# A change to a kernel

A Trainium2 kernel in Tile. Each change is traced through the code before it is run; then its result is given, and at the end why.

## The inputs

From the reference program:

~~~python
D_MODEL = 1024
BATCH = 1
SEQ = 1024
DEPTH = 2
MEM_TOKENS = 256
N_MIXERS = 2
MIX_WIDTH = 2 * D_MODEL
XATTN_WIDTH = MIX_WIDTH // 4
TOKEN_WIDTH = MIX_WIDTH - XATTN_WIDTH
XATTN_HEADS = 4
XATTN_HEAD_DIM = XATTN_WIDTH // XATTN_HEADS
S5_GROUP = 16
S5_STATE = 64
S5_GROUPS = TOKEN_WIDTH // S5_GROUP
GDN_HEAD_DIM = 128
GDN_V_HEADS = TOKEN_WIDTH // GDN_HEAD_DIM
GDN_QK_HEADS = GDN_V_HEADS // 2
GDN_QK_WIDTH = GDN_QK_HEADS * GDN_HEAD_DIM
CONV_WIDTH = 4
CHUNK = 64
NORM_EPS = 1e-6
S5_IN = 2 * TOKEN_WIDTH + 2 * XATTN_WIDTH
GDN_IN = 2 * GDN_QK_WIDTH + TOKEN_WIDTH + 2 * GDN_V_HEADS + TOKEN_WIDTH + 2 * XATTN_WIDTH
kernel_name = "hybrid_s5_gdn_xattn_trunk"
_first_inputs = setup_inputs
_narrow_inputs = setup_inputs
~~~

The reference program's inputs, by name, type and shape:

~~~text
x: float32 [1, 1024, 1024]
mem: float32 [1, 256, 1024]
norm_w: float32 [2, 1024]
w_out: float32 [2, 2048, 1024]
mem_norm_w: float32 [2, 1024]
w_mem_kv: float32 [2, 1024, 1024]
s5_w_in: float32 [1, 1024, 4096]
s5_lambda_re: float32 [1, 96, 64]
s5_lambda_im: float32 [1, 96, 64]
s5_log_step: float32 [1, 96]
s5_b_re: float32 [1, 96, 64, 16]
s5_b_im: float32 [1, 96, 64, 16]
s5_c_re: float32 [1, 96, 16, 64]
s5_c_im: float32 [1, 96, 16, 64]
s5_d: float32 [1, 1536]
s5_w_glu: float32 [1, 1536, 1536]
s5_b_glu: float32 [1, 1536]
gdn_w_in: float32 [1, 1024, 5656]
gdn_conv_w: float32 [1, 4, 3072]
gdn_a_log: float32 [1, 12]
gdn_dt_bias: float32 [1, 12]
gdn_norm_w: float32 [1, 128]
final_norm_w: float32 [1024]
~~~

## The kernel

This version passes the check below. Parts that the changes do not touch are left out, as marked.

~~~python
import math
from contextlib import ExitStack
from functools import partial
from itertools import cycle
import concourse.bass as bass
import concourse.tile as tile
from concourse import mybir
from concourse._compat import with_exitstack
from concourse.masks import make_identity
F32 = mybir.dt.float32
F32R = mybir.dt.float32r
I32 = mybir.dt.int32
AF = mybir.ActivationFunctionType
ALU = mybir.AluOpType
MUL, ADD, SUB = ALU.mult, ALU.add, ALU.subtract
AX = mybir.AxisListType.X
PSUM = bass.MemoryType.PSUM
# ... lines 18 to 20 left out
L = 1024
KD = 8
TAU = 8
NG = 96
def drain(steps):
    while True:
        try:
            next(steps)
        except StopIteration as e:
            return e.value
class Ordered:
    def __init__(self, tc, eng):
        self.tc, self.eng, self.on = tc, eng, False
    def pin(self, ins):
        return self.tc.keep_in_program_order(ins) if self.on else ins
    def matmul(self, *a, **kw):
        return self.pin(self.eng.matmul(*a, **kw))
    def transpose(self, *a, **kw):
        return self.pin(self.eng.transpose(*a, **kw))
class Kern:
    def __init__(self, tc, A, out):
        self.tc, self.nc, self.A, self.out = tc, tc.nc, A, out
        self.v, self.act, self.pe, self.pool = self.nc.vector, self.nc.scalar, Ordered(tc, self.nc.tensor), self.nc.gpsimd
        self.n = 0
    def tl(self, pool, shape, name, dt=F32, bufs=None):
        kw = {"bufs": bufs} if bufs else {}
        return pool.tile(list(shape), dt, name=name, tag=name, **kw)
    def once(self, pool, shape, name, dt=F32):
        self.n += 1
        return pool.tile(list(shape), dt, name=f"{name}_{self.n}", bufs=1)
    def dma(self, out, in_):
        self.nc.sync.dma_start(out=out, in_=in_)
    def tt(self, out, a, b, op, eng=None):
        (eng or self.v).tensor_tensor(out=out, in0=a, in1=b, op=op)
# ... lines 55 to 59 left out
    def stt(self, out, a, s, b, op0, op1):
        self.v.scalar_tensor_tensor(out=out, in0=a, scalar=s, in1=b, op0=op0, op1=op1)
    def split(self, src, hi, lo, eng=None):
# ... lines 63 to 77 left out
        for _ in range(3):
# ... lines 79 to 86 left out
        mm(ps, lhsT=wh, rhs=rh, start=start, stop=False)
        mm(ps, lhsT=wh, rhs=rl, start=False, stop=False)
        mm(ps, lhsT=wl, rhs=rh, start=False, stop=stop)
    def weight(self, src, cols=128, nk=8):
        ring = next(self.rings)
        raw = ring.tile([128, nk, cols], F32, name="wraw", tag="wraw")
        hi = ring.tile([128, nk, cols], F32R, name="whi", tag="whi")
        lo = ring.tile([128, nk, cols], F32R, name="wlo", tag="wlo")
        with self.tc.high_priority(offset=self.ahead):
# ... lines 96 to 98 left out
    def project(self, pieces, rhs, n=512, m=128):
        return drain(self.project_by_k(pieces, rhs, n, m))
    def project_by_k(self, pieces, rhs, n=512, m=128):
        at = (lambda c, k, s: rhs[k][c][:, s]) if isinstance(rhs, list) else (lambda c, k, s: rhs[c][:, k, s])
        toks = rhs[0][0].shape[1] if isinstance(rhs, list) else rhs[0].shape[2]
        nh = toks // n
        ps = [self.pp.tile([128, n], F32, name="pp", tag="pp") for _ in range(nh)]
        K = sum(p.shape[1] for p in pieces)
        k = 0
        for p in pieces:
            hi, lo = self.weight(p, cols=p.shape[2], nk=p.shape[1])
            for j in range(p.shape[1]):
                yield
                for h in range(nh):
                    s = slice(h * n, h * n + n)
                    self.mm3(ps[h][0:m], (hi[:, j], lo[:, j]), (at(0, k, s), at(1, k, s)),
                             k == 0, k == K - 1)
                k += 1
        return ps
    def constants(self, cp):
# ... lines 119 to 127 left out
        self.late = []
        for nm, shape in (("mnw", (128, 2, 8)), ("nw", (128, 2, 8)), ("fnw", (128, 8)),
                          ("s5_d", (16, 96)), ("b_glu", (128, 12)), ("conv_w", (128, 24, 4)),
                          ("gnw", (128, 1))):
            t = self.once(cp, shape, nm)
            if nm not in ("mnw", "nw"):
                self.late.append((t, nm))
            setattr(self, nm, t)
    def square_sum(self, wp, acc, x, first, bufs=2, eng=None):
# ... lines 137 to 145 left out
    def rstd_cols(self, wp, acc, nch, name):
        nt = acc.shape[1] // 128
        ss = self.pa.tile([128, 512], F32, name="ps_a", tag="ps_a")
# ... lines 149 to 154 left out
    def on_partitions(self, wp, cols, name):
        out = []
        nt = cols.shape[1]
        for t0 in range(0, nt, 4):
            n = min(4, nt - t0)
            rb = self.pa.tile([128, 512], F32, name="ps_a", tag="ps_a")
# ... lines 161 to 164 left out
            out.append(rb[:, 0:128 * n])
        return out
    def rows_to(self, dst, halves):
        o = 0
        for r in halves:
            self.act.copy(dst[:, o:o + r.shape[1]], r)
            o += r.shape[1]
    def weighted(self, x, w, hi, lo):
        self.act.activation(hi, x, AF.Copy, scale=w)
        self.stt(lo, x, w, hi.bitcast(F32), MUL, SUB)
    def memory_inputs(self, wp):
        mt = self.memT = self.once(wp, (128, 8, 256), "memT")
        with self.tc.high_priority(offset=5000):
            self.dma(self.mnw, self.A["mnw"])
            self.act.copy(self.once(wp, (128, 1), "table"), self.ones[:, 0:1])
            for k in range(0, 8, 2):
                self.dma(mt[:, k:k + 2], self.A["memT"][k:k + 2].rearrange("k p t -> p k t"))
    def memory_norm(self, wp):
        acc = self.once(wp, (128, 256), "macc")
# ... lines 184 to 190 left out
        self.mrow = self.once(wp, (128, 256), "mrow")
        self.rows_to(self.mrow, self.on_partitions(wp, mcol, "mn"))
    def memory(self, layer, wp):
        mt = self.memT
        hh, hl = self.tl(wp, (128, 8, 256), "mh", F32R), self.tl(wp, (128, 8, 256), "ml", F32R)
        for k in range(8):
            self.weighted(mt[:, k], self.mnw[:, layer, k:k + 1], hh[:, k], hl[:, k])
        if layer == 0:
            self.memory_norm(wp)
        for ct in range(8):
            ps, = self.project([self.A["w_kv"][layer, ct]], (hh, hl), n=256)
            t = self.tl(wp, (128, 256), "kvt", bufs=2)
            self.tt(t, ps, self.mrow, MUL)
            if ct >= 4:
                pt = self.pa.tile([128, 512], F32, name="ps_a", tag="ps_a")
                for b in range(2):
                    self.pe.transpose(pt[:, 128 * b:128 * b + 128], t[:, 128 * b:128 * b + 128], self.ident)
                t = self.tl(wp, (128, 256), "kvu", bufs=2)
                self.act.copy(t, pt[:, 0:256])
            self.dma(self.kvd[layer][ct], t)
    def scaled(self, out, ps, rb, fn=None):
        n = ps[0].shape[1]
        for i, p in enumerate(ps):
            s = slice(n * i, n * i + n)
            with self.tc.high_priority(offset=self.ahead):
                self.tt(out[:, s], p, rb[:, s], MUL)
        if fn is not None:
# ... lines 218 to 227 stand in the diff
        kv = []
        for o in (0, 4):
            raw = self.tl(ap, (128, 256), f"kvr{o}")
            self.dma(raw, self.kvd[layer][o + h])
            kv.append([self.tl(ap, (128, 256), f"kv{o}{i}", F32R) for i in "hl"])
            self.split(raw, *kv[-1])
        (kh, kl), (vh, vl) = kv
        q, sg = self.tl(ap, (128, 512), "q"), self.tl(ap, (128, 512), "sg")
        self.dma(q, self.qx[h][:, hs])
        self.dma(sg, self.gx[h][:, hs])
        qh, ql = self.tl(ap, (128, 512), "qh", F32R), self.tl(ap, (128, 512), "ql", F32R)
        self.split(q, qh, ql)
        pr = self.tl(ap, (128, 4, 256), "pr")
        mx, sm = self.tl(ap, (128, 4), "mx"), self.tl(ap, (128, 4), "sm")
        for t2 in range(2):
            sc = self.pa.tile([128, 2, 256], F32, name="ps_a", tag="ps_a")
            for j in range(2):
                t = 2 * t2 + j
                s = slice(128 * t, 128 * t + 128)
# ... lines 247 to 249 left out
            self.ts(m, m, -scale, MUL)
            for j in range(2):
                t = 2 * t2 + j
                self.act.activation(pr[:, t], sc[:, j], AF.Exp, bias=mx[:, t:t + 1], scale=scale,
# ... lines 254 to 257 left out
        yield
        ph, pl = self.tl(ap, (128, 2, 512), "ph", F32R), self.tl(ap, (128, 2, 512), "pl", F32R)
        for b in range(2):
            pt = self.pa.tile([128, 512], F32, name="ps_a", tag="ps_a")
            for t in range(4):
                self.pe.transpose(pt[:, 128 * t:128 * t + 128], pr[:, t, 128 * b:128 * b + 128], self.ident)
            self.act.copy(ph[:, b], pt)
            self.tt(pl[:, b], pt, ph[:, b].bitcast(F32), SUB)
        po = self.pa.tile([128, 512], F32, name="ps_a", tag="ps_a")
        for b in range(2):
            d = slice(128 * b, 128 * b + 128)
# ... lines 269 to 271 left out
        self.dma(dst[:, hs], yx)
        yield
    def s5_parameters(self, pool, tmp):
        nc, v, tt, ts, stt, A = self.nc, self.v, self.tt, self.ts, self.stt, self.A
        f = math.factorial
        def T(shape=(128, NG), dt=F32):
            return self.once(tmp, shape, "s5t", dt)
        def P(name, shape=(128, NG)):
            t = self.once(pool, shape, "s5" + name)
            setattr(self, "s5" + name, t)
            return t
        lr, li, ls = T(), T(), T()
        self.dma(lr, A["lam_re"])
        self.dma(li, A["lam_im"])
        self.dma(ls, A["log_step"].broadcast_to([128, NG]))
        sgn, nsgn = P("sgn", (128, 1)), P("nsgn", (128, 1))
# ... lines 288 to 290 left out
        def exp(x):
            xc, m, r, p, e = T(), T(), T(), T(), T(dt=I32)
# ... lines 293 to 295 left out
            ts(m, m, MAGIC, SUB)
            stt(r, m, -0.693359375, xc, MUL, ADD)
            stt(r, m, 2.12194440e-4, r, MUL, ADD)
            ts(p, r, 1.0 / 5040, MUL)
            for k in (720, 120, 24, 6, 2, 1):
                stt(p, p, 1.0 / k, r, ADD, MUL)
# ... lines 302 to 305 left out
            stt(p, x, lo, p, ALU.is_ge, MUL)
            return p
        dt = exp(ls)
        x, th, k, r = T(), T(), T(), T()
# ... lines 310 to 313 left out
        ts(k, k, MAGIC, SUB)
# ... lines 315 to 401 left out
        for nm, src in (("fh", fh), ("fe", e)):
            dst = P(nm, (128, 12, 4))
# ... lines 404 to 411 left out
    def s5_groups(self, wp, steps):
        def T(name, shape, bufs=None):
            return self.tl(wp, shape, name, F32, bufs)
        def load(ct):
            U[ct] = T("U", (128, 8, 128))
            self.dma(U[ct].rearrange("p g k -> p (g k)"), self.ud[ct].rearrange("t (h g) k -> (t h) (g k)", g=8))
# ... lines 418 to 446 left out
        slot = {0: [(scan, 1, 0)], 2: [(maps, 2, 0)], 5: [(out, 0), (load, 2), (inputs, 3)], 6: [(powers, 3, 0)],
                8: [(scan, 1, 1), (rotate, 2)], 11: [(maps, 2, 1), (response, 2)], 12: [(powers, 3, 1)]}
        for ct in range(-3, 12):
# ... lines 450 to 454 left out
        drain(steps)
    def s5_powers(self, ct, hf, wp, bc):
        tt = self.tt
        def T(name, shape, bufs=None):
# ... lines 459 to 465 left out
        def mt(t, k):
# ... lines 467 to 478 left out
        p1 = self.pa.tile([128, 4, 128], F32, name="ps_a", tag="ps_a")
# ... lines 480 to 483 left out
        p2 = self.pa.tile([128, 128], F32, name="ps_a", tag="ps_a")
# ... lines 485 to 490 left out
    def s5_rotations(self, ct, wp):
        act, tt = self.act, self.tt
        ke, E = self.tl(wp, (128, 4, 128), "ke", F32, 1), self.tl(wp, (128, 2, 4, 128), "E", F32, 1)
# ... lines 494 to 497 left out
        act.activation(rn, kf, AF.Copy, bias=MAGIC)
        self.stt(kf, rn, MAGIC, kf, SUB, SUB)
        tt(kf, kf, ke, SUB)
        act.activation(rn, kf, AF.Copy, bias=MAGIC)
# ... lines 502 to 504 left out
        act.activation(kf, kf, AF.Sin, scale=SC)
        act.activation(rn, rn, AF.Sin, bias=self.s5hp, scale=-SC)
        both = []
        for hf in range(2):
# ... lines 509 to 513 left out
    def s5_scan(self, ct, hf, wp, U, R, wb):
        v, act, pe, tt = self.v, self.act, self.pe, self.tt
        ga = 8 * ct + 4 * hf
        er, ei = R[:, 0], R[:, 1]
        def T(name, shape, bufs=None):
# ... lines 519 to 524 left out
        pv = self.pa.tile([128, 4, 128], F32, name="ps_a", tag="ps_a")
# ... lines 526 to 545 left out
        py = self.pa.tile([128, 4, 128], F32, name="ps_a", tag="ps_a")
# ... lines 547 to 554 left out
    def layer1(self):
        tc, A = self.tc, self.A
        P = partial(tc.tile_pool, reuse_waits="tile")
        with P(name="h1", bufs=1) as hp:
            h = self.hidden(hp)
            with P(name="s5p", bufs=1, side="right") as sp:
                with P(name="s5tmp", bufs=1, side="right") as tmp, P(name="mem", bufs=1, side="right") as mp:
# ... lines 562 to 564 left out
                    with P(name="ld1", bufs=1, side="right") as wp:
# ... lines 566 to 584 left out
                        for i in range(2):
                            drain(self.s5_input(i, h, wp))
# ... lines 587 to 591 left out
                        for i in range(2, 4):
                            drain(self.s5_input(i, h, wp))
                with P(name="s5w", bufs=2, side="right") as wp:
                    tiles = iter([partial(self.s5_input, i, h) for i in range(4, 12)] +
                                 [partial(self.s5_gate, i, h) for i in range(12)] +
                                 [partial(self.attention_input, i, h) for i in range(8)])
                    def steps():
                        for one in range(25):
                            yield from next(tiles)(wp)
# ... lines 601 to 616 left out
            with P(name="pj", bufs=2, side="right") as pw:
                todo = list(tiles)
                for i, one in enumerate(todo):
                    drain(one(pw))
# ... lines 621 to 626 left out
        for ct in range(12):
# ... lines 628 to 650 left out
        with P(name="yo", bufs=1, side="right") as yp, P(name="x1", bufs=1, side="right") as xp:
# ... lines 652 to 654 left out
            for half in range(2):
# ... lines 656 to 661 left out
                for ct in range(KD):
# ... lines 663 to 671 left out
                    self.stt(lo, per(x), w, hi.bitcast(F32), MUL, SUB)
# ... lines 673 to 684 left out
    def s5_input(self, i, h, wp):
        ps = yield from self.project_by_k([self.A["s5_w_in"][i]], h)
        t = self.tl(wp, (128, L), "pj")
        self.scaled(t, ps, h[2])
        self.dma(self.ud[i].rearrange("t c k -> c t k"), t.rearrange("c (t k) -> c t k", t=TAU))
    def s5_gate(self, i, h, wp):
        ps = yield from self.project_by_k([self.A["s5_w_in"][12 + i]], h)
        t = self.tl(wp, (128, L), "pj")
        self.scaled(t, ps, h[2], AF.Silu)
        self.dma(self.gate[i], t)
    def attention_input(self, i, h, wp):
        ps = yield from self.project_by_k([self.A["s5_w_in"][24 + i // 2 + 4 * (i % 2)]], h)
        t = self.tl(wp, (128, L), "pj")
        self.scaled(t, ps, h[2], AF.Silu if i % 2 else None)
        self.dma((self.gx if i % 2 else self.qx)[i // 2], t)
    def gdn_scalars(self, sp, wp, h):
        v, act, pe, tt, ts, stt, A = self.v, self.act, self.pe, self.tt, self.ts, self.stt, self.A
        def P(name):
            t = self.once(sp, (128, 8, 12), "g" + name)
            setattr(self, "g" + name, t)
            return t
        def T():
            return self.once(wp, (128, 8, 12), "gt")
        w2 = self.w_ab
        ps = [self.pp.tile([128, 512], F32, name="pp", tag="pp") for _ in range(2)]
        for k in range(KD):
            for i, p in enumerate(ps):
                s = slice(512 * i, 512 * i + 512)
# ... lines 713 to 717 left out
        ab, cross = self.once(wp, (24, L), "ab"), self.once(wp, (24, L), "ab")
        for i, p in enumerate(ps):
            s = slice(512 * i, 512 * i + 512)
            act.copy(cross[:, s], p[32:56])
            tt(ab[:, s], p[0:24], cross[:, s], ADD)
        tt(ab, ab, h[2][0:24], MUL)
        pt = self.pa.tile([128, 512], F32, name="ps_a", tag="ps_a")
        for c in range(8):
            pe.transpose(pt[:, 24 * c:24 * c + 24], ab[:, 128 * c:128 * c + 128], self.ident[0:24, 0:24])
        src = pt[:, 0:192].rearrange("p (c h) -> p c h", c=8)
        al, db = self.once(wp, (128, 12), "al"), self.once(wp, (128, 12), "db")
        self.dma(al, A["a_log"].broadcast_to([128, 12]))
        self.dma(db, A["dt_bias"].broadcast_to([128, 12]))
        def bc(t):
            return t.unsqueeze(1).broadcast_to([128, 8, 12])
        x, e, u, l, g = T(), T(), T(), T(), T()
        tt(x, src[:, :, 0:12], bc(db), ADD)
        act.activation(e, x, AF.Abs)
        act.activation(e, e, AF.Exp, scale=-1.0)
        act.activation(al, al, AF.Exp)
        ts(u, e, 1.0, ADD)
        act.activation(l, u, AF.Ln)
        stt(g, u, -1.0, e, ADD, SUB)
        v.reciprocal(out=u, in_=u)
        tt(g, g, u, MUL)
        tt(l, l, g, SUB)
        stt(x, x, 0.0, l, ALU.max, ADD)
        stt(g, x, -1.0, bc(al), MUL, MUL)
        be = P("be")
        act.activation(be, src[:, :, 12:24], AF.Sigmoid)
        tri, sel = self.once(wp, (128, 128), "tri"), self.once(wp, (128, 128), "sel")
        self.pool.affine_select(out=tri, in_=self.ones, pattern=[[1, 128]], compare_op=ALU.is_ge, fill=0.0,
                                base=0, channel_multiplier=-1)
        self.pool.affine_select(out=sel, in_=self.ones, pattern=[[0, 128]], compare_op=ALU.is_ge, fill=0.0,
                                base=-127, channel_multiplier=1)
        pg = self.pa.tile([128, 512], F32, name="ps_a", tag="ps_a")
        flat = lambda t: t.rearrange("p c h -> p (c h)")
        pe.matmul(pg[:, 0:96], lhsT=tri, rhs=flat(g), start=True, stop=True)
        G, eG, dl, eL = P("G"), P("eG"), P("dl"), P("eL")
        act.copy(flat(G), pg[:, 0:96])
        pl = self.pa.tile([128, 512], F32, name="ps_a", tag="ps_a")
        pe.matmul(pl[:, 0:96], lhsT=sel, rhs=flat(G), start=True, stop=True)
        act.activation(flat(eL), pl[:, 0:96], AF.Exp)
# ... lines 761 to 766 stand in the diff
        self.pe.transpose(pr[0:96, 0:128], t.rearrange("p c h -> p (c h)"), self.ident)
        sb = self.once(wp, (96, 128), "rows")
# ... lines 769 to 776 stand in the diff
        for j in range(1, 4):
            self.stt(o, x[:, j:j + L], self.conv_w[:, ct, j:j + 1], o, MUL, ADD)
        self.act.activation(o, o, AF.Silu)
        self.dma(self.qkv[ct], o)
        return o
    def token_major(self, wp, ct, o):
        for c4 in range(2):
            pt = self.pa.tile([128, 4, 128], F32, name="ps_a", tag="ps_a")
            for j in range(4):
                c = 4 * c4 + j
                self.pe.transpose(pt[:, j], o[:, 128 * c:128 * c + 128], self.ident)
            if ct >= 6:
                kt = self.tl(wp, (128, 4, 128), "ktt")
                self.act.copy(kt, pt)
# ... lines 791 to 795 left out
    def gdn_norms(self, sp, wp):
        tt, ts, act = self.tt, self.ts, self.act
        var = self.once(wp, (128, 8, 12), "nv")
        ts(var, self.ssq, EPS, ADD)
        y = self.rsqrt(wp, var, (128, 8, 12), "qk")
        self.rq, self.rk = self.once(sp, (128, 8, 6), "rq"), self.once(sp, (128, 8, 6), "rk")
        ts(self.rq, y[:, :, 0:6], 128 ** -0.5, MUL)
        ts(self.rk, y[:, :, 6:12], 1.0, MUL)
        rk2 = self.rk.unsqueeze(3).broadcast_to([128, 8, 6, 2])
        v4 = lambda t: t.rearrange("p c (h e) -> p c h e", e=2)
        br = self.once(wp, (128, 8, 12), "br")
        tt(v4(br), v4(self.gbe), rk2, MUL)
        self.rows(wp, br, self.Brow)
        self.nbr, self.dlr = self.once(sp, (128, 8, 12), "nbr"), self.once(sp, (128, 8, 12), "dlr")
        self.stt(self.nbr, br, -1.0, self.geG, MUL, MUL)
        tt(v4(self.dlr), v4(self.gdl), rk2, MUL)
    def g_tiles(self, gp):
        once, v = self.once, self.v
        self.negm = once(gp, (128, 128), "negm")
# ... lines 815 to 822 stand in the diff
        cs = slice(128 * c, 128 * c + 128)
        kq = self.tl(gp, (128, 3, 2, 128), "kq")
# ... lines 825 to 850 stand in the diff
        self.dma(self.ATd[c, hf], AT)
# ... lines 852 to 858 stand in the diff
                pe.transpose(pt[:, h], MT[:, h0 + h], self.ident)
            h1 = slice(h0, h0 + n)
# ... lines 861 to 886 stand in the diff
            s = slice(32 * b, 32 * b + 32)
            self.dma(N[s, :, s], self.Dn[c // 2][c % 2, b, h6].rearrange("h j i -> j h i"))
        for b in range(2):
# ... lines 890 to 895 stand in the diff
                pe.matmul(y[a:a + 32, h], lhsT=Lm[b:b + 32, h, a:a + 32], rhs=N[b:b + 32, h, b:b + 32],
                          start=True, stop=True, tile_position=(b, a))
# ... lines 898 to 903 stand in the diff
                      tile_position=(0, 0))
            pe.matmul(z[32:64, h], lhsT=Y1[0:32, h], rhs=T64[0:32, h, 0:32], start=True, stop=True,
                      tile_position=(0, 32))
            pe.matmul(z[64:96, h], lhsT=T22[64:96, h], rhs=Y1[64:96, h], start=True, stop=True,
                      tile_position=(64, 64))
# ... lines 909 to 928 stand in the diff
        cs = slice(128 * c, 128 * c + 128)
        sh = (128, 6, 128)
        h6 = slice(6 * hf, 6 * hf + 6)
        S = self.S
        def two(n=(4, 2)):
            return [self.pa.tile([128, 4, 128], F32, name="ps_a", tag="ps_a") for _ in n]
        def parts(ps):
            return ((slice(0, 4), ps[0]), (slice(4, 6), ps[1][:, 0:2]))
        def col(t):
            return t[:, c, h6].unsqueeze(2).broadcast_to([128, 6, 128])
        first, last = c == 0, c == 7
        kq = None if first else self.load_kq(c, hf, gp)
        AT, N, vT = (self.tl(gp, sh, nm) for nm in ("AT", "N", "vT"))
        self.dma(N, self.Nd[c, hf])
        self.dma(AT, self.ATd[c, hf])
# ... lines 944 to 947 left out
        def state(i):
            ps = two()
            for j in range(3):
                h = 6 * hf + 2 * j
                pe.matmul(ps[j // 2][:, 2 * (j % 2):2 * (j % 2) + 2], lhsT=kq[:, j, i], rhs=S[:, h:h + 2],
                          start=True, stop=True)
            return ps
        r = self.tl(gp, sh, "r")
        ps = two()
# ... lines 957 to 960 left out
        if not first:
            ps = state(0)
            for h in range(6):
                stt(r[:, h], ps[h // 4][:, h % 4], self.nbr[:, c, 6 * hf + h:6 * hf + h + 1], r[:, h], MUL, ADD)
        ps = two()
        for h in range(6):
            pe.matmul(ps[h // 4][:, h % 4], lhsT=N[:, h], rhs=r[:, h], start=True, stop=True)
        vn = self.tl(gp, sh, "vn")
        vd = None if last else self.tl(gp, sh, "vd")
        for s, p in parts(ps):
            if not last:
                tt(vd[:, s], p, col(self.dlr)[:, s], MUL)
            act.copy(vn[:, s], p)
        o = self.tl(gp, sh, "o", bufs=3)
        if not first:
            ps = state(1)
            for h in range(6):
                act.activation(o[:, h], ps[h // 4][:, h % 4], AF.Copy,
                               scale=self.geG[:, c, 6 * hf + h:6 * hf + h + 1])
        if not last:
# ... lines 981 to 984 left out
            if first:
                for s, p in parts(ps):
                    act.copy(S[:, h6][:, s], p)
            for h in range(0 if first else 6):
                q = 6 * hf + h
                stt(S[:, q], S[:, q], self.geL[:, c, q:q + 1], ps[h // 4][:, h % 4], MUL, ADD)
        ps = two()
        for h in range(6):
            pe.matmul(ps[h // 4][:, h % 4], lhsT=AT[:, h], rhs=vn[:, h], start=True, stop=True)
        for s, p in parts(ps):
            if first:
                act.copy(o[:, s], p)
# ... lines 997 to 999 left out
    def g_norm(self, c, hf, o, gp):
        act, pe, tt, ts = self.act, self.pe, self.tt, self.ts
        cs = slice(128 * c, 128 * c + 128)
# ... lines 1003 to 1006 left out
        rq = self.rq[:, c, 3 * hf:3 * hf + 3].unsqueeze(2).broadcast_to([128, 3, 2])
# ... lines 1008 to 1011 left out
        y = self.rsqrt(gp, ss, (128, 6), "on")
        y2 = y.rearrange("p (j e) -> p j e", e=2)
        tt(y2, y2, rq, MUL)
        tt(o, o, y.unsqueeze(2).broadcast_to([128, 6, 128]), MUL)
        oT = self.tl(gp, (128, 6, 128), "oT")
        for h0, n in ((0, 4), (4, 2)):
            ps = self.pa.tile([128, 4, 128], F32, name="ps_a", tag="ps_a")
            for h in range(n):
                pe.transpose(ps[:, h], o[:, h0 + h], self.ident)
            act.activation(oT[:, h0:h0 + n], ps[:, 0:n], AF.Copy, scale=self.gnw)
        self.dma(self.oT[6 * hf:6 * hf + 6, :, cs].rearrange("t p k -> p t k"), oT)
    def out2_inputs(self, half, yp, *pools):
        hs = slice(512 * half, 512 * half + 512)
        y = self.half_tiles(yp, 512, lambda i: 1)
        for i, k in enumerate([12, 13, 14, 15] + list(range(12))):
# ... lines 1027 to 1037 left out
    def out2(self, half, y, wp):
        n = 512
        hs = slice(n * half, n * half + n)
        acc = self.tl(wp, (128, n), "facc")
        xo = []
        for ct in range(KD):
            w = self.A["w_out"][1, ct]
            pieces = w[:, 0:8], w[:, 8:16]
            x = self.tl(wp, (128, n), "xr", bufs=2)
            k = slice(n // TAU * half, n // TAU * (half + 1))
            self.dma(x.rearrange("p (t k) -> p t k", t=TAU),
                     self.x1[ct].rearrange("p (t k) -> p t k", t=TAU)[:, :, k])
            xo.append(self.tl(wp, (128, n), f"xo{ct}"))
# ... lines 1051 to 1055 left out
            if half == 1 and ct == KD - 1:
                self.last_column(wp, pieces, y, add, xo, acc)
            else:
                add(self.project(pieces, y)[0], slice(0, n))
            yield
        if half == 0:
            s = slice(0, n)
            rb, = self.on_partitions(wp, self.rstd_cols(wp, acc, 1024, "fn"), "fn")
            self.out_scale(wp, xo, rb, half, s)
            yield
    def last_column(self, wp, pieces, y, add, xo, acc):
        w = [self.weight(p) for p in pieces]
        blocks = slice(0, 256), slice(256, 512)
        ps = [self.pp.tile([128, 256], F32, name="pp", tag="pp") for _ in blocks]
        def products(b, half):
            for k in range(8 * half, 8 * half + 8):
                hi, lo = (t[:, k % 8] for t in w[half])
                self.mm3(ps[b], (hi, lo), [t[:, blocks[b]] for t in y[k]], k == 0, k == 15)
        products(0, 0)
        products(0, 1)
        add(ps[0], blocks[0])
        products(1, 0)
        col = self.rstd_cols(wp, acc[:, blocks[0]], 1024, "fn")
        products(1, 1)
        rb = self.on_partitions(wp, col, "fn")[0]
        add(ps[1], blocks[1])
        col = self.rstd_cols(wp, acc[:, blocks[1]], 1024, "fn")
        self.out_scale(wp, xo, rb, 1, blocks[0])
        self.out_scale(wp, xo, self.on_partitions(wp, col, "fn")[0], 1, blocks[1])
    def out_scale(self, wp, xo, rb, half, s):
        o = slice(512 * half + s.start, 512 * half + s.stop)
        n = s.stop - s.start
        r = self.tl(wp, (128, n), "fr")
        self.act.copy(r, rb)
        for k in range(KD):
            if k % 3 == 2:
                self.act.activation(xo[k][:, s], xo[k][:, s], AF.Copy, scale=self.fnw[:, k:k + 1])
                self.tt(xo[k][:, s], xo[k][:, s], r, MUL, self.pool)
            else:
                self.stt(xo[k][:, s], xo[k][:, s], self.fnw[:, k:k + 1], rb, MUL, MUL)
            (self.nc.scalar if k % 2 else self.nc.sync).dma_start(out=self.out[k][:, o], in_=xo[k][:, s])
    def layer2(self, st, h):
        tc, A = self.tc, self.A
        P = partial(tc.tile_pool, reuse_waits="tile")
        gs = ExitStack()
        sp = gs.enter_context(P(name="gs", bufs=1, side="right"))
# ... lines 1102 to 1108 stand in the diff
                    o = self.conv(ct, h, wp)
                    if before:
                        self.token_major(tp, *before)
                    before = ct, o
                self.token_major(tp, *before)
            with P(name="gn", bufs=1, side="right") as np_:
# ... lines 1115 to 1143 stand in the diff
        steps = iter([(c, hf) for c in range(8) for hf in range(2)])
        with P(name="at2", bufs=1, side="right") as ap:
            attend = self.chain(self.attention(1, hd, half, ap, self.yT2[hd])
                                for half in range(2) for hd in range(4))
            pending = []
            def step():
                pending.append(self.g_step(*next(steps), gp))
                return norm if len(pending) > 1 else lambda: None
            def norm():
                self.g_norm(*pending.pop(0), gp)
            for g in range(4, 12):
                after = step()
                if g < 8:
                    next(attend)
                self.gate_tile(g, h, ap)
                after()
                if g < 8:
                    next(attend)
# ... lines 1162 to 1164 left out
            yp = o2.enter_context(P(name="o2y", bufs=1))
            for i in range(4):
                next(attend)
# ... lines 1168 to 1170 left out
                next(attend)
                after()
        wp = o2.enter_context(P(name="o2w", bufs=1))
        fill = self.out2(0, y, wp)
        for i in range(6):
            after = step()
            if i:
                next(fill)
# ... lines 1179 to 1181 left out
        with P(name="o2z", bufs=1, side="right") as y2p:
            y = self.out2_inputs(1, y2p, (yp, 3), (y2p, 2))
            last = self.out2(1, y, wp)
            for gen in (fill, fill, fill, last, last, fill):
                next(gen)
            for _ in last:
# ... lines 1188 to 1191 left out
    def chain(gens):
        for g in gens:
            yield from g
    def build(self):
        tc = self.tc
        with ExitStack() as st:
            E = st.enter_context
            dr = E(tc.tile_pool(name="dram", bufs=1, space=DRAM))
            def D(name, n, shape=(128, L)):
# ... lines 1201 to 1203 left out
            self.yT = dr.tile([16, 128, L], F32, name="yT")
            self.x1, self.gate2 = D("x1", 8), D("gate2", 12)
            self.yT2 = dr.tile([4, 128, L], F32, name="yT2")
            self.qkvd = dr.tile([24, 128, L], F32, name="qkv")
            self.qkv = [self.qkvd[i] for i in range(24)]
            self.kt = dr.tile([8, 128, 6, 128], F32, name="ktok")
            self.oT = dr.tile([12, 128, L], F32, name="oTd")
            self.kvd = [D(f"kv{i}", 8, (128, 256)) for i in range(2)]
            self.qx, self.gx = D("qx", 4), D("gx", 4)
            self.Grow, self.Brow = (dr.tile([96, 128], F32, name=n) for n in ("Grow", "Brow"))
            self.Dm, self.Dn, self.Dt = (D(n, 4, (2, 4, 12, 32, 32)) for n in ("Dm", "Dn", "Dt"))
            self.ATd, self.Nd = (dr.tile([8, 2, 128, 6, 128], F32, name=n) for n in ("ATd", "Nd"))
            cp = E(tc.tile_pool(name="const", bufs=1))
            self.ring = E(tc.tile_pool(name="ring", bufs=2))
            self.rings = cycle([self.ring])
            self.pp = E(tc.tile_pool(name="pp", bufs=4, space=PSUM))
            self.pa = E(tc.tile_pool(name="pa", bufs=4, space=PSUM))
            self.wlo_eng, self.ahead, self.wq = self.v, 600, self.nc.scalar
# ... lines 1222 to 1224 left out
def tile_trunk(ctx, tc, A, out):
    Kern(tc, A, out).build()
def _layout(I):
    import numpy as np
    I = {k: np.asarray(v) for k, v in I.items()}
# ... lines 1230 to 1234 left out
    w5, wg = I["s5_w_in"][0], I["gdn_w_in"][0]
# ... lines 1236 to 1240 left out
    ct = [I[n][0].transpose(2, 0, 1) for n in ("s5_c_re", "s5_c_im")]
# ... lines 1242 to 1267 left out
def _program(arrays):
# ... lines 1269 to 1271 left out
    A = {k: nc.dram_tensor(f"in_{k}_dram", a.shape, mybir.dt.from_np(a.dtype), kind="ExternalInput").ap()
# ... lines 1273 to 1285 left out
~~~

## The check

Each version is built for the chip and then run in the instruction-level simulator with its race detector on. The run must end, and the outputs must be finite and agree with the reference within bounds. A version can fail by a data race, a semaphore race, a deadlock, NaN or inf, wrong values, a read of memory that it has not written, or a refusal by the build. The simulator fills memory that was never written with NaN and refuses most reads of bytes that still belong to an earlier tile. Tile gives a tile its slot at its first write; tiles of one tag take their slots in the order in which the code first writes them, while other ready work may be reordered; a deadlock over slots is found when the kernel is built.

## Change 1, to the kernel above

~~~diff
--- before.py
+++ after.py
@@ -218,10 +218,11 @@
             self.act.activation(out, out, fn)
     def attention_inputs(self, h, wq, wg, rhs, wp):
         def one(w, dst, fn):
+            ps = yield from self.project_by_k([w], rhs)
             t = self.tl(wp, (128, L), "pj")
-            self.scaled(t, self.project([w], rhs), rhs[2], fn)
+            self.scaled(t, ps, rhs[2], fn)
             self.dma(dst, t)
-        return [partial(one, wq, self.qx[h], None), partial(one, wg, self.gx[h], AF.Silu)]
+        return [one(wq, self.qx[h], None), one(wg, self.gx[h], AF.Silu)]
     def attention(self, layer, h, half, ap, dst):
         scale = 128 ** -0.5
         hs = slice(512 * half, 512 * half + 512)
@@ -761,6 +762,7 @@
         tt(flat(dl), pl[:, 0:96], flat(G), SUB)
         act.activation(dl, dl, AF.Exp)
         act.activation(eG, G, AF.Exp)
+        act.mul(P("nG"), G, -1.0)
         self.rows(wp, G, self.Grow)
     def rows(self, wp, t, dst):
         pr = self.pa.tile([128, 512], F32, name="ps_a", tag="ps_a")
@@ -769,8 +771,10 @@
         self.act.copy(sb, pr[0:96, 0:128])
         self.dma(dst, sb)
     def conv(self, ct, h, wp):
-        ps = self.project([self.A["g_w_in"][ct]], h)
-        x, o = self.tl(wp, (128, L + 3), "cx"), self.tl(wp, (128, L), "co")
+        return drain(self.conv_by_k(ct, h, wp))
+    def conv_by_k(self, ct, h, wp):
+        ps = yield from self.project_by_k([self.A["g_w_in"][ct]], h)
+        x, o = self.tl(wp, (128, L + 3), "cx", bufs=2), self.tl(wp, (128, L), "pj")
         self.v.memset(x[:, 0:3], 0.0)
         self.scaled(x[:, 3:3 + L], ps, h[2])
         self.ts(o, x[:, 0:L], self.conv_w[:, ct, 0:1], MUL)
@@ -815,8 +819,8 @@
         v.memset(self.negm, 0.0)
         self.pool.affine_select(out=self.negm, in_=self.negm, pattern=[[1, 128]], compare_op=ALU.is_ge,
                                 fill=-1e30, base=0, channel_multiplier=-1)
-        self.Nb = [once(gp, (128, 6, 128), "N") for _ in range(2)]
-        self.T64 = [once(gp, (64, 6, 64), "T64") for _ in range(2)]
+        self.Nb = [once(gp, (128, 6, 128), "N") for _ in range(4)]
+        self.T64 = [once(gp, (64, 6, 64), "T64") for _ in range(4)]
         for t in self.Nb + self.T64:
             self.pool.memset(t, 0.0)
     def load_kq(self, c, hf, gp):
@@ -825,26 +829,31 @@
         for i, t0 in ((0, 6), (1, 0)):
             self.dma(kq[:, :, i], self.qkvd[t0 + 3 * hf:t0 + 3 * hf + 3, :, cs].rearrange("t p k -> p t k"))
         return kq
-    def g_scores(self, c, hf, gp):
-        act, pe, tt, stt = self.act, self.pe, self.tt, self.stt
+    def g_decay(self, c, hf, gp):
         sh = (128, 6, 128)
         kq = self.load_kq(c, hf, gp)
         E, Eb = self.tl(gp, sh, "E"), self.tl(gp, sh, "Eb")
         r0 = 12 * c + 6 * hf
         for t, src in ((E, self.Grow), (Eb, self.Brow)):
             self.dma(t, src[r0:r0 + 6, :].unsqueeze(0).broadcast_to([128, 6, 128]))
+        self.tt(E, E, self.negm.unsqueeze(1).broadcast_to([128, 6, 128]), ADD)
         for h in range(6):
-            stt(E[:, h], E[:, h], self.gG[:, c, 6 * hf + h:6 * hf + h + 1], self.negm, SUB, ADD)
-        act.activation(E, E, AF.Exp)
-        tt(Eb, Eb, E, MUL, self.pool)
-        AT, MT = self.tl(gp, sh, "AT"), self.tl(gp, sh, "MT")
-        for j in range(3):
-            ps = self.pa.tile([128, 2, 128], F32, name="ps_a", tag="ps_a")
-            pe.matmul(ps, lhsT=kq[:, j, 0], rhs=kq[:, j], start=True, stop=True)
-            rk = self.rk[:, c, 3 * hf + j:3 * hf + j + 1]
-            e2 = slice(2 * j, 2 * j + 2)
-            for i, (o, e) in enumerate(((MT, Eb), (AT, E))):
-                stt(o[:, e2], ps[:, i].unsqueeze(1).broadcast_to([128, 2, 128]), rk, e[:, e2], MUL, MUL)
+            q = 6 * hf + h
+            self.act.activation(E[:, h], E[:, h], AF.Exp, bias=self.gnG[:, c, q:q + 1])
+        self.tt(Eb, Eb, E, MUL)
+        return kq, E, Eb
+    def g_scores(self, c, hf, gp, kq, E, Eb):
+        for js in ((0, 1), (2,)):
+            ps = self.pa.tile([128, 2, 2, 128], F32, name="ps_a", tag="ps_a")
+            for j in js:
+                self.pe.matmul(ps[:, j % 2], lhsT=kq[:, j, 0], rhs=kq[:, j], start=True, stop=True)
+            for j in js:
+                q = 3 * hf + j
+                self.act.activation(kq[:, j], ps[:, j % 2], AF.Copy, scale=self.rk[:, c, q:q + 1])
+        MT, AT = Eb, E
+        for i, t in enumerate((MT, AT)):
+            t = t.rearrange("p (j e) i -> p j e i", e=2)
+            self.tt(t, kq[:, :, i].unsqueeze(2).broadcast_to([128, 3, 2, 128]), t, MUL)
         for b in range(4):
             s = slice(32 * b, 32 * b + 32)
             self.dma(self.Dm[c // 2][c % 2, b, 6 * hf:6 * hf + 6].rearrange("h j i -> j h i"), MT[s, :, s])
@@ -852,7 +861,7 @@
         return MT
     def g_lower(self, MT, gp):
         act, pe = self.act, self.pe
-        Lm = self.tl(gp, (128, 6, 96), "L", bufs=12)
+        Lm = self.tl(gp, (128, 6, 96), "L", bufs=11)
         for h0, n in ((0, 4), (4, 2)):
             pt = self.pa.tile([128, 4, 128], F32, name="ps_a", tag="ps_a")
             for h in range(n):
@@ -861,26 +870,30 @@
             act.copy(Lm[32:64, h1, 0:32], pt[32:64, 0:n, 0:32])
             act.copy(Lm[64:128, h1], pt[64:128, 0:n, 0:96])
         return Lm
-    def g_blocks(self, pair, gp):
+    def g_blocks(self, half, gp):
         n = 96
-        M, N = self.tl(gp, (n, 32, 32), "XM", bufs=1), self.tl(gp, (n, 32, 32), "XN", bufs=1)
+        M, N = self.tl(gp, (n, 2, 32, 32), "XM", bufs=1), self.tl(gp, (n, 2, 32, 32), "XN", bufs=1)
         flat = "c b h j i -> (c b h) (j i)"
-        self.dma(M.rearrange("p j i -> p (j i)"), self.Dm[pair].rearrange(flat))
+        for q in range(2):
+            self.dma(M[:, q].rearrange("p j i -> p (j i)"), self.Dm[2 * half + q].rearrange(flat))
         self.pool.memset(N, 0.0)
-        self.v.memset(N.rearrange("p a b -> p (a b)")[:, 0:1024:33], 1.0)
+        for q in range(2):
+            self.v.memset(N[:, q].rearrange("p a b -> p (a b)")[:, 0:1024:33], 1.0)
         for m in range(31, 0, -1):
             w = 32 - m
-            t = self.tl(gp, (n, 256), "XT", bufs=1)[:, 0:m * w].rearrange("p (j i) -> p j i", i=w)
-            self.tt(t, M[:, 0:m, m:m + 1].broadcast_to([n, m, w]),
-                    N[:, m:m + 1, m:32].broadcast_to([n, m, w]), MUL)
-            self.tt(N[:, 0:m, m:32], N[:, 0:m, m:32], t, SUB)
-        T = self.tl(gp, (n, 32, 32), "XM", bufs=1)
-        self.act.copy(T, N.rearrange("p j i -> p i j"))
-        for dst, src in ((self.Dn, N), (self.Dt, T)):
-            self.dma(dst[pair].rearrange(flat), src.rearrange("p j i -> p (j i)"))
+            t = self.tl(gp, (n, 512), "XT", bufs=1)[:, 0:2 * m * w].rearrange("p (q j i) -> p q j i", j=m, i=w)
+            self.tt(t, M[:, :, 0:m, m:m + 1].broadcast_to([n, 2, m, w]),
+                    N[:, :, m:m + 1, m:32].broadcast_to([n, 2, m, w]), MUL)
+            self.tt(N[:, :, 0:m, m:32], N[:, :, 0:m, m:32], t, SUB)
+            yield
+        T = self.tl(gp, (n, 2, 32, 32), "XM", bufs=1)
+        for q in range(2):
+            self.act.copy(T[:, q], N[:, q].rearrange("p j i -> p i j"))
+            for dst, src in ((self.Dn, N), (self.Dt, T)):
+                self.dma(dst[2 * half + q].rearrange(flat), src[:, q].rearrange("p j i -> p (j i)"))
     def g_inverse(self, c, hf, gp, Lm):
         act, pe = self.act, self.pe
-        N, T64 = self.Nb[hf], self.T64[hf]
+        N, T64 = self.Nb[2 * (c % 2) + hf], self.T64[2 * (c % 2) + hf]
         T22 = self.tl(gp, (128, 6, 32), "T22")
         h6 = slice(6 * hf, 6 * hf + 6)
         for b in range(4):
@@ -890,6 +903,7 @@
             s = slice(32 * b, 32 * b + 32)
             self.dma(T64[s, :, s], self.Dt[c // 2][c % 2, b, h6].rearrange("h i j -> i h j"))
         self.dma(T22[64:96], self.Dt[c // 2][c % 2, 2, h6].rearrange("h i j -> i h j"))
+        yield
         y = self.pa.tile([128, 6, 32], F32, name="ps_a", tag="ps_a")
         for h in range(6):
             for a, b in ((0, 32), (64, 96)):
@@ -898,6 +912,7 @@
         Y1 = self.tl(gp, (128, 6, 32), "Y1")
         for a in (0, 64):
             act.copy(Y1[a:a + 32], y[a:a + 32])
+        yield
         z = self.pa.tile([128, 6, 32], F32, name="ps_a", tag="ps_a")
         for h in range(6):
             pe.matmul(z[0:32, h], lhsT=T64[0:32, h, 0:32], rhs=Y1[0:32, h], start=True, stop=True,
@@ -909,20 +924,80 @@
         act.mul(N[0:32, :, 32:64], z[0:32], -1.0)
         act.mul(N[64:96, :, 96:128], z[64:96], -1.0)
         act.mul(T64[32:64, :, 0:32], z[32:64], -1.0)
+        yield
         y2 = self.pa.tile([128, 6, 64], F32, name="ps_a", tag="ps_a")
         for h in range(6):
             pe.matmul(y2[0:64, h], lhsT=Lm[64:128, h, 0:64], rhs=N[64:128, h, 64:128], start=True, stop=True,
                       tile_position=(64, 0))
         Y2 = self.tl(gp, (64, 6, 64), "Y2")
         act.copy(Y2, y2[0:64])
+        yield
         z2 = self.pa.tile([128, 6, 64], F32, name="ps_a", tag="ps_a")
         for h in range(6):
             pe.matmul(z2[0:64, h], lhsT=T64[:, h], rhs=Y2[:, h], start=True, stop=True, tile_position=(0, 0))
         act.mul(N[0:64, :, 64:128], z2[0:64], -1.0)
         self.dma(self.Nd[c, hf], N)
+    def g_units(self, h, wp, gp):
+        A = self.A
+        units = [(c, hf) for c in range(8) for hf in range(2)]
+        decay, mt, low, inv = {}, {}, {}, {}
+        def prepare(u):
+            decay[u] = self.g_decay(*units[u], gp)
+        def scores(u):
+            mt[u] = self.g_scores(*units[u], gp, *decay.pop(u))
+        def lower(u):
+            low[u] = self.g_lower(mt.pop(u), gp)
+        def blocks(i):
+            if i not in inv:
+                inv[i] = self.g_blocks(i[1], gp)
+            next(inv[i], None)
+        def load(u):
+            inv[u] = self.g_inverse(*units[u], gp, low.pop(u))
+            next(inv[u])
+        def inverse(u):
+            next(inv[u], None)
+        at = {}
+        def put(t, what, arg):
+            at.setdefault(t, []).append(partial(what, arg))
+        for u in range(16):
+            i, late = u % 8, u // 8
+            s = 6 * i + 62 * late
+            put(s - 6, prepare, u)
+            put(s, scores, u)
+            put(s + 4, lower, u)
+            s = (77 + 6 * i, 139 + 5 * i)[late]
+            put(s - 4, load, u)
+            for j in range(4):
+                put(s + 3 * j, inverse, u)
+        for half, s in ((0, 45), (1, 107)):
+            for i in range(32):
+                put(s + 3 * i // 4, blocks, ("b", half))
+        light = [one for hd in range(4) for one in
+                 self.attention_inputs(hd, A["g_w_in"][36 + hd], A["g_w_in"][40 + hd], h, wp)]
+        light += [self.gate_by_k(g, h, wp) for g in range(4)]
+        tiles = [self.conv_by_k(ct, h, wp) for ct in range(12, 19)] + light
+        tiles += [self.conv_by_k(ct, h, wp) for ct in range(19, 24)]
+        def steps():
+            for one in tiles:
+                yield from one
+        go = steps()
+        for t in range(-8, 0):
+            for what in at.pop(t, ()):
+                what()
+            next(go)
+        self.pe.on = True
+        for t in range(0, 1 + max(at)):
+            for what in at.pop(t, ()):
+                what()
+            next(go, None)
+        drain(go)
+        self.pe.on = False
     def gate_tile(self, g, h, wp):
+        drain(self.gate_by_k(g, h, wp))
+    def gate_by_k(self, g, h, wp):
+        ps = yield from self.project_by_k([self.A["g_w_in"][24 + g]], h)
         t = self.tl(wp, (128, L), "pj")
-        self.scaled(t, self.project([self.A["g_w_in"][24 + g]], h), h[2], AF.Silu)
+        self.scaled(t, ps, h[2], AF.Silu)
         self.dma(self.gate2[g], t)
     def g_step(self, c, hf, gp):
         act, pe, tt, ts, stt = self.act, self.pe, self.tt, self.ts, self.stt
@@ -1102,7 +1177,7 @@
         self.ssq = self.once(sp, (128, 8, 12), "ssq")
         with P(name="gtmp", bufs=1, side="right") as wp:
             self.gdn_scalars(sp, wp, h)
-        with P(name="cv", bufs=2, side="right") as wp:
+        with P(name="cv", bufs=3, side="right") as wp:
             with P(name="tm", bufs=2, side="right") as tp:
                 before = None
                 for ct in range(12):
@@ -1115,29 +1190,7 @@
                 self.gdn_norms(sp, np_)
             with P(name="g1", bufs=2, side="right") as gp:
                 self.g_tiles(gp)
-                units = [[(c, hf) for c in (2 * p, 2 * p + 1) for hf in range(2)] for p in range(4)]
-                fills = [[partial(self.conv, ct, h, wp) for ct in range(12 + 3 * p, 15 + 3 * p)] for p in range(4)]
-                fills += [[], []]
-                for hd in range(4):
-                    fills[hd + 1] += self.attention_inputs(hd, A["g_w_in"][36 + hd], A["g_w_in"][40 + hd], h, wp)
-                fills[4] += [partial(self.gate_tile, g, h, wp) for g in range(1)]
-                fills[5] += [partial(self.gate_tile, g, h, wp) for g in range(1, 4)]
-                Lm = {}
-                for p in range(6):
-                    mt, lag = [], []
-                    fill = iter(fills[p])
-                    if 0 < p < 5:
-                        self.g_blocks(p - 1, gp)
-                    for i in range(5):
-                        if i < 4 and p < 4:
-                            mt.append((units[p][i], self.g_scores(*units[p][i], gp)))
-                        if i and p < 4:
-                            u, m = mt.pop(0)
-                            Lm[u] = self.g_lower(m, gp)
-                        next(fill, lambda: None)()
-                        if i < 4 and p >= 2:
-                            u = units[p - 2][i]
-                            self.g_inverse(*u, gp, Lm.pop(u))
+                self.g_units(h, wp, gp)
         g2 = ExitStack()
         gp = g2.enter_context(P(name="g2", bufs=2, side="right"))
         self.S = self.once(gp, (128, 12, 128), "S")
~~~

### Trace

1. Inventory by hunk.
 - `attention_inputs`: becomes two generators, tag `pj`.
 - `gdn_scalars`: new `gnG`, 384 B per partition in pool `gs`.
 - `conv`: a generator; `cx` has bufs=2, and `o` moves from tag `co` to `pj`.
 - `g_tiles`: four `Nb` and four `T64` instead of two.
 - `g_scores`: split into `g_decay` and `g_scores`. The products go back into `kq`, `AT`/`MT` alias `E`/`Eb`, and the PSUM tile is [128,2,2,128].
 - `g_lower`: `L` ring 12 to 11.
 - `g_blocks`: two pairs at once (`XM`, `XN`, `XT` doubled), with yields.
 - `g_inverse`: index `2 * (c % 2) + hf`, four yields.
 - `g_units`: timetable with PE pinned. `gate_by_k`. Pool `cv` bufs 3. The old loop is removed.

2. `gnG`. `P("nG")` sets `self.gnG`; `act.mul(P("nG"), G, -1.0)` comes after `act.copy(flat(G), pg[:, 0:96])`. It is read as `self.gnG[:, c, q:q + 1]` with q = 6*1+5 = 11 at most, inside 12. It is a [128,1] bias, which ScalarE takes as a per-partition pointer. Writer and name agree.

3. Decay value. The old form was (Grow - G) + negm, then Exp. The new form adds negm first, then Exp with bias -G. Where kept, negm is 0 and the value is unchanged. Where masked, the argument is about -1e30 and Exp gives 0. No infinity minus infinity arises, so no NaN source.

4. Scores. For js=(0,1), two matmuls fill `ps[:, 0]` and `ps[:, 1]`, 256 fp32 each, together exactly 2 KiB. Does the second `start=True` harm the first? The Trainium skill's PSUM page says that it clears bits and not data; each group is a single matmul, so the first result survives. For j=2, `ps[:, 0]` of a fresh tile is written and only that is read.
 `kq[:, j]` is overwritten after the matmul that reads it, and the matmuls for other j read other slices. `rk` index 3*hf+j is at most 5 of 6. i=0 is k·k, multiplied into Eb to give MT; i=1 is k·q into E to give AT, the same pairing as the removed stt. The views are [128,3,2,128], three free dims, all in SBUF starting at partition 0. `Eb` took E's decay by `self.tt(Eb, Eb, E, MUL)` before AT overwrites E. Values hold.

5. Slots of `kq`, `E`, `Eb` (2 each). prepare(u) is at s-6, scores at s, lower at s+4, prepare(u+2) at s+6. First: u=0 at -6, 0, 4; prepare(2) at 6. Late: u=8 has s=62 and prepare at 56, after lower(6)=40. At t=0 `scores(0)` is put before `prepare(1)`. No slot waits on a later reader.

6. Blocks against their inputs. Half 0 needs Dm[0], Dm[1], i.e. u=0..7, scored at 0..42; blocks start at 45. Thirty-one yields (m=31..1) plus a finishing call make 32, and `range(32)` gives 32. The last is at 45 + 3*31//4 = 68; load(0) is at 73. Half 1: scores 62..104, blocks 107..130, load(8) at 135. Every Dm, Dn and Dt read follows its write in program order.

7. Block arithmetic. m=31: w=1, XT uses 62 elements. m=16: w=16, 2*256=512, exactly the tile. m=1: 62. The views [96,2,m,w] have three free dims. The diagonal stride 33 over 0:1024 gives 32 ones per q. `T` reuses slot XM after M's last read at m=1, and half 1's M waits only for half 0's output DMAs. Could ("b", half) keys clash with integer u in `inv`? They are distinct types.

8. `g_inverse` calls. `load` stops after the DMAs; the four `inverse` calls at s, s+3, s+6, s+9 run y, z, y2 and z2 with the final store. Four yields, five calls: complete. `Nb[u % 4]`: u ends at s+9, u+4 loads at s+20 early or s+16 late, and u=7 (ends 128) precedes load(11). T22 is last read at s+3, while u+2 loads at s+8 or s+6. Are the zeros in the two added tiles written? `for t in self.Nb + self.T64` covers all eight. Later units rewrite only the same blocks, so unwritten blocks stay zero.

9. The `L` ring of 11 is the tightest place. The twelfth tile, u=11, is written by lower at 80+4=84; it needs L(0) free, whose last reader y2 is at 77+6=83. u=12: 90 against 89. u=15: 108 against inverse(4)'s y2 at 77+24+6=107. With PE pinned to program order, each reader precedes the transposes of the tile that wants its slot. A ring one smaller would need 78 after 83; eleven suffices.

10. PSUM under pinning. Each `ps_a` tile is opened and evacuated inside one step, never across a yield. One projection at a time holds two `pp` tiles of four, since `steps` runs tiles in turn; the next pair is opened after `scaled` is emitted. The weight ring of 2 is likewise consumed in order. Whether `mm3` calls the wrapped engine is in left-out lines, but either route leaves this order acyclic.

11. Timetable end. 24 tiles of 8 yields make 192 ticks. The loops give 8 + 184 (last time 139+35+9=183) = 192, then `drain(go)` finishes the last tile. Convs 12..23, 8 attention inputs and gates 0..3 are all emitted; gates 4..11 remain in the later loop.

12. `conv` in the first loop: `drain` returns the generator's `return o`. o(ct-1) and o(ct) are both live in `pj`, which has 3 slots.

13. Space at the g1 phase, per partition. Old g1: 512+6144+3072+6144+24576+27648+9216+3072+3072 = 83456. Changes: N +6144, T64 +3072, AT/MT -12288, L -2304, XM/XN +8192, XT +1024 = +3840. `cv`: 24640 becomes 8256+12288 = 20544, -4096. `gs`: +384. Net +128.
 With h about 69632 (its row taken as 4096), ring 24576 and gs 3840, the new sum is 87296+20544+69632+24576+3840 = 205888 against about 212992. The visible constants are near 2000 B; `w_ab` and others are left out, so the total is not closed. In later phases only +384 B remains.

14. Weighing. Slots, DRAM order, shapes, PSUM and values all close. The riskiest new access is lower(11) writing the slot of L(0), closed by `put(s + 3 * j, inverse, u)` at 83 against `put(s + 4, lower, u)` at 84. What remains is an SBUF total with a few hundred bytes of growth and the unseen behaviour of pinning. The forecast is a pass.

Verdict before the run: it passes the check (chance of passing: 80 in 100).

### Result

The version passed the check. It also gave the right result on a Trainium2 chip.

## Why change 1 passed

A near version deadlocked:

~~~text
DeadlockException: Deadlock detected!
Tile cx_12919 (needed by I-12921, InstMemset from kernel.py::778) is waiting for a slot of tag 'cx' (without tag= or offset=, a tile's tag is its name) of pool 'cv' (bufs=2); all of that tag's slots are held by cx_12571, cx_12757.
Tile L_11105 (needed by I-11111, InstTensorCopy from kernel.py::870) is waiting for a slot of tag 'L' (without tag= or offset=, a tile's tag is its name) of pool 'g1' (bufs=11); all of that tag's slots are held by L_10099, L_10203, L_10288, L_10392, L_10496, L_10613, L_10737, L_10862, L_10989, L_9891, L_9995.
[cut]
~~~

From that version to this one:

~~~diff
--- before.py
+++ after.py
@@ -961,13 +961,14 @@
             at.setdefault(t, []).append(partial(what, arg))
         for u in range(16):
-            put(7 * u - 6, prepare, u)
-            put(7 * u, scores, u)
-            put(7 * u + 4, lower, u)
-            i = u % 8
-            s = 84 + 6 * i if u < 8 else 140 + 5 * i
-            put(s - 5, load, u)
+            i, late = u % 8, u // 8
+            s = 6 * i + 62 * late
+            put(s - 6, prepare, u)
+            put(s, scores, u)
+            put(s + 4, lower, u)
+            s = (77 + 6 * i, 139 + 5 * i)[late]
+            put(s - 4, load, u)
             for j in range(4):
                 put(s + 3 * j, inverse, u)
-        for half, s in ((0, 52), (1, 108)):
+        for half, s in ((0, 45), (1, 107)):
             for i in range(32):
                 put(s + 3 * i // 4, blocks, ("b", half))
~~~

The tightest place is the ring `Lm = self.tl(gp, (128, 6, 96), "L", bufs=11)`. The twelfth tile, u=11, needs the slot of u=0. That slot's last reader is the y2 matmul of `inverse`, two calls after the first, at s+6.

In the passing version `s = (77 + 6 * i, 139 + 5 * i)[late]` puts that read at 83, and `put(s + 4, lower, u)` with s = 6*3 + 62 puts the new tile at 84. The margin stays one tick through u=15, 108 against 107.

In the near version `put(7 * u + 4, lower, u)` gives 81, and `s = 84 + 6 * i if u < 8 else 140 + 5 * i` puts the reader at 90. The code sets `self.pe.on = True`, so matmuls and transposes sent through the wrapper keep program order. The y2 matmul that would free the slot stands behind the transposes of `lower(11)` at 81 and of `lower(12)` at 88. Those transposes write `ps_a` tiles, not `L`. What waits for the `L` slot are the `act.copy` calls that empty them. By the code, the two calls hold two `ps_a` tiles each, which are all four slots, so y2 at 90 finds no PSUM slot; the message, which is cut, does not show this link. The message agrees: an `L` tile waits while eleven others hold all the slots. The `cx` wait is likely a consequence, a later conv held behind the same PE order; the message is cut and names no pair.

The deciding rule, that a slot's release must not stand on the pinned engine behind work whose evacuation waits for that slot when that work holds all the PSUM slots that the release needs, rests on the code; the message confirms the wait for the `L` slot.

The trace in hindsight. The forecast was right. Step 9 decided it: it found the eleven-slot ring as the tightest place and counted 84 against 83, 90 against 89 and 108 against 107; all three recount correctly. Its reason, PE program order, is the one that the near run supports. 

The pass settles the doubt of step 13: the build found space, though the exact total, including `w_ab` and other left-out constants, stays unformed. It also settles that the pinned order has no cycle. Step 10 left open whether `mm3` uses the wrapped engine; the pass does not tell which. The remark on a smaller ring, u=10 at 78 against 83, counts correctly, but it does not show a deadlock: at 83 only the two `ps_a` tiles of `lower(10)` would be held, and y2 could still take a slot. That ring was not run. The correct result on a Trainium2 chip is reported separately from the simulator pass.

To carry over. When a timetable with an engine pinned to program order feeds a ring of slots, compare for each new tile its tick with that of the last reader of the tile whose slot it takes, at the first reuse and at the last.
